# Gated linear plus sliding-window attention mixer, then product-key expert retrieval layer

A Trainium2 kernel in raw Bass, and a series of changes to it. Each change is traced through the code, then its result is given.

The kernel has two programs, each a block with one instruction stream per engine, ordered by semaphores that count tiles, heads or slots. `mixer_program` handles a sampled batch first and then eight tiles of 128 rows, mixing a gated linear recurrence with sliding-window attention, and stores each `mixT` to `mix_scratch`. `peer_program` projects each tile, and the Vector engine's `choose` picks the best 16 product keys for each of 8 heads, one tile ahead of the expert work. The 128 expert rows per token are gathered by the Pool queue into an eight-slot `ring`, dotted on Vector, weighted on Scalar and accumulated into the PSUM tensor `Y` by PE. `slot_free`, `top_done`, `y_free` and `yo_free` return slots, score banks, `Y` and `yo` to their producers.

## The inputs

The reference program's inputs, by name, type and shape:

~~~text
x_prompt: float32 [1, 1024, 1024]
x_sample: float32 [8, 1, 1024]
state_hgrn: float32 [1, 8, 4, 128, 128]
cache_k: float32 [1, 8, 128, 2, 64]
cache_v: float32 [1, 8, 128, 2, 64]
meta_tokens: float32 [16, 1024]
lb_logits: float32 [2, 512]
norm_mix: float32 [1, 1024]
w_in: float32 [1, 1024, 2816]
hgrn_norm: float32 [1, 4, 128]
attn_sink: float32 [1, 8]
w_out: float32 [1, 1024, 1024]
norm_ffn: float32 [1, 1024]
peer_wq: float32 [1, 1024, 2048]
peer_keys: float32 [1, 8, 2, 128, 128]
peer_u: float32 [1, 16384, 1024]
peer_v: float32 [1, 16384, 1024]
norm_final: float32 [1024]
~~~

## The kernel

This version passes the check below. Parts that the changes do not touch are left out, as marked.

~~~python
from contextlib import ExitStack
import numpy as np
import concourse.bass as bass
from concourse import mybir
F32 = mybir.dt.float32
U32 = mybir.dt.uint32
I32 = mybir.dt.int32
ALU = mybir.AluOpType
ACT = mybir.ActivationFunctionType
AX = mybir.AxisListType
P = 128
DM = 1024
KT = DM // P
NB = 8
META = 16
NS = 8
HH = 4
DK = 128
HW = HH * DK
SH = 8
KV = 2
HD = 64
GQ = SH // KV
WIN = 128
EPS = 1e-6
SCALE = HD ** -0.5
OFF_Q, OFF_F, OFF_I, OFF_G = 0, HW, 2 * HW, 3 * HW
OFF_AQ, OFF_AK = 4 * HW, 4 * HW + SH * HD
IN_W = OFF_AK + 2 * KV * HD
LEVELS = 7
GRAMS = LEVELS + 1
PH = 8
TOPK = 16
NKEY = 128
NEXP = NKEY * NKEY
SLOTS = PH * TOPK
RING = 8
DIAGS = 4
LOW = -3.0e38
def standalone(eng, idle):
    eng.sem_inc(idle, 1)
def mixer_program(nc, io):
    with ExitStack() as ctx:
        def sb(name, shape, dt=F32):
            return ctx.enter_context(nc.sbuf_tensor("a_" + name, shape, dt))
        def sem(name):
            return ctx.enter_context(nc.semaphore("a_" + name))
        def bank(name):
            return ctx.enter_context(nc.psum_tensor("a_" + name, [P, 512], F32))
# ... lines 50 to 111 left out
        OO, DS, OA = S0, S1, G1
        GB = [G0, G1]
# ... lines 114 to 123 left out
        S = {n: sem(n) for n in names}
        idle = S["idle"]
        NC_IN = 8
        NS_IN = 7
        block = ctx.enter_context(nc.Block())
        @block.sync
        def _(sp):
            sp.dma_start(xs[:], io["x_all"][0:P, :]).then_inc(x_in, 16)
            w = io["w_in"].rearrange("(k p) n -> p k n", p=P)
            for dst, src in ((ident[:], io["ident"]), (gmix[:], io["norm_mix"].broadcast_to([P, DM])),
# ... lines 134 to 138 left out
                             (sinkc[:], io["attn_sink"].rearrange("a h -> h a"))):
                with nc.allow_non_contiguous_dma(reason="a few small constants"):
                    sp.dma_start(dst, src).then_inc(c_in, 16)
            for lo, hi, s in ((OFF_Q, OFF_I, w_fq), (OFF_I, IN_W, w_rest)):
# ... lines 143 to 155 left out
            sp.dma_start(io["new_k_s"][:, WIN - 1, :], qkr[0:NS, 4, :, :].rearrange("p a c -> p (a c)")).then_inc(s_out, 16)
            sp.wait_ge(S["va_ready"], 1)
            sp.dma_start(io["new_v_s"][:, WIN - 1, :], va[0:NS, 1, :]).then_inc(s_out, 16)
            sp.wait_ge(S["sam_ready"], 1 + NS)
            sp.dma_start(io["new_state_s"].rearrange("n k v -> k n v"), s0[:]).then_inc(s_out, 16)
            sp.wait_ge(S["xn_ready"], 1)
            sp.dma_start(xs[:], io["x_all"][P:2 * P, :]).then_inc(x_in, 16)
            sp.wait_ge(S["xn_ready"], 2)
            sp.dma_start(xs[:], io["x_all"][2 * P:3 * P, :]).then_inc(x_in, 16)
            def loads(i, more):
                sp.wait_ge(S["xn_ready"], i + 3)
                sp.dma_start(rope[:], io["rope"][bass.ds((i + 1) * P, P), :].rearrange("p (a c) -> p a c", a=2)).then_inc(side_in, 16)
                sp.dma_start(wmask[:], io["wmask"][bass.ds(i * P, P), :]).then_inc(side_in, 16)
                if more:
                    sp.dma_start(xs[:], io["x_all"][bass.ds((i + 3) * P, P), :]).then_inc(x_in, 16)
            def store(t):
                sp.wait_ge(S["mixT_ready"], t + 1)
                sp.dma_start(io["mix_scratch"][bass.ds(t - 1, 1)].rearrange("a p k c -> (a p) k c"), mixT[:]).then_inc(mix_out, 16)
            loads(0, True)
            sp.wait_ge(S["mixT_ready"], 1)
            sp.dma_start(io["mix_scratch"][NB], mixT[:]).then_inc(mix_out, 16)
            with sp.Fori(1, NB - 1) as i:
                loads(i, True)
                store(i)
            loads(NB - 1, False)
            store(NB - 1)
            store(NB)
            sp.wait_ge(S["st_ready"], NB + 1)
            sp.dma_start(io["new_state_p"].rearrange("h p v -> p h v"), st[:]).then_inc(s_out, 16)
            sp.dma_start(io["new_k_p"], qkr[:, 4, :, :].rearrange("p a c -> p (a c)")).then_inc(s_out, 16)
            sp.dma_start(io["new_v_p"], va[:, 1, :]).then_inc(s_out, 16)
            sp.wait_ge(s_out, 16 * 8)
            sp.wait_ge(mix_out, 16 * (NB + 1))
            sp.wait_ge(x_in, 16 * (NB + 2))
        def sampled_pe(pe):
            pe.wait_ge(S["v_ready"], 1)
            pe.wait_ge(s_in, 16 * NS_IN)
            for b in range(NS):
                if b >= 2:
                    pe.wait_ge(S["sam_ready"], b)
                pe.matmul((G0, G1)[b % 2][:], sel[:, b, :], vv[0:NS, :], start=True, stop=True).then_inc(S["pe_sam"], 1)
            pe.wait_ge(S["sam_ready"], 1 + NS)
            for h in range(HH):
# ... lines 199 to 207 left out
            for b in range(NS):
                pe.matmul((G0, G1)[b // 4][0:SH, (b % 4) * P:(b % 4 + 1) * P], qbd[:, b, :], kcT[:, b, :], start=True, stop=True)
                m = pe.matmul(FB[0:SH, b:b + 1], qbd[:, b, :], kT[:, 1, b:b + 1], start=True, stop=True)
            m.then_inc(S["pe_sam"], 1)
# ... lines 212 to 228 left out
        def sampled_act(act, readout_norm):
            readout_norm(0, NS)
            act.wait_ge(S["pe_sam"], NS + 1)
            act.activation(kcT[:, 0:4, :], bank4(T0), ACT.Copy)
            act.activation(kcT[:, 4:8, :], bank4(T1), ACT.Copy).then_inc(S["act_sam"], 1)
            act.wait_ge(S["sam_ready"], 2 + NS)
            act.activation(sc, sc, ACT.Exp)
            act.activation(sx[:, 2, :], sx[:, 1, :], ACT.Exp, scale=-1.0, bias=sinkc[:]).then_inc(S["act_sam"], 1)
            act.wait_ge(S["pe_sam"], NS + 3)
            act.activation(pTs, T0[:, 0:NS * SH], ACT.Copy).then_inc(S["act_sam"], 1)
        def sampled_vector(v, mix_a):
            v.memset(qd[:], 0.0)
# ... lines 241 to 292 left out
            v.wait_ge(S["pe_mix"], 1)
            v.tensor_copy(mixT[:, 0:4, 0:NS], T1[:, 64:64 + 4 * NS].rearrange("p (k b) -> p k b", k=4)).then_inc(S["mixT_ready"], 1)
            v.drain()
            v.tensor_copy(sx[:, 0, :], sx[:, 1, :]).then_inc(S["mixa_ready"], 1)
        @block.tensor
        def _(pe):
# ... lines 299 to 329 left out
            def scores(t, n):
                if n == 0:
                    pe.wait_ge(S["qkT_ready"], t + 1)
                else:
                    pe.wait_ge(S["sm_ready"], 2 * (t - 1) + 1)
                for s, out in enumerate((S0, S1)):
                    for a in range(2):
                        lo = HD * s
                        m = pe.matmul(out[:, a * 256:(a + 1) * 256], qT[lo:lo + HD, 2 * n + a, :],
                                      kT[lo:lo + HD, :, :].rearrange("p a c -> p (a c)"), start=True, stop=True)
                m.then_inc(S["pe_S"], 1)
# ... lines 341 to 410 left out
            sampled_pe(pe)
            pe.wait_ge(S["mixT_ready"], 1)
            x_transposes(1)
            project_f(1)
# ... lines 415 to 419 left out
            project_g(1)
            def tile(t, behind, ahead):
                if ahead:
                    x_transposes(t + 1)
                pe.wait_ge(S["q_ready"], t + 1)
                gram(t, 0)
                if ahead:
                    pe.wait_ge(S["v_ready"], t + 1)
                    project_f(t + 1)
                if behind:
                    mix_transposes(t - 1)
                gram(t, 1)
                pe.wait_ge(S["mixT_ready"], t)
                qk_transposes(t)
                if ahead:
                    pe.wait_ge(S["gg_ready"], t + 1)
                    project_q(t + 1)
                gram(t, 2)
                gram(t, 3)
                scores(t, 0)
                if ahead:
                    project_aq(t + 1)
                gram(t, 4)
                gram(t, 5)
                scores(t, 1)
                if ahead:
                    project_akv(t + 1)
                gram(t, 6)
                gram(t, 7)
                if ahead:
                    project_v(t + 1)
                pe.wait_ge(S["m_ready"], t)
                state_products(t)
                readout(t)
                if ahead:
                    project_g(t + 1)
                for n in range(4):
                    p_transposes(t, n)
                values(t)
# ... lines 459 to 464 left out
        def _(act):
            def norm(t):
                act.wait_ge(x_in, 16 * t + 16)
                if not isinstance(t, int) or t > 0:
                    act.wait_ge(S["pe_xT"], t)
                act.activation(xn[:], xs[:], ACT.Square, accum_out=ss[:, 0:1])
                act.drain()
                act.activation(ss[:, 1:2], ss[:, 0:1], ACT.Ln, bias=EPS, scale=1.0 / DM)
                act.drain()
                act.activation(ss[:, 2:3], ss[:, 1:2], ACT.Exp, scale=-0.5).then_inc(S["r_ready"], 1)
                act.drain()
            def take_xT(t):
                act.wait_ge(S["pe_xT"], t + 1)
                act.activation(xT[:, 0:4, :], bank4(T0), ACT.Copy)
                act.activation(xT[:, 4:8, :], bank4(T1), ACT.Copy).then_inc(S["xT_ready"], 1)
                act.drain()
            def forget_exp(n):
# ... lines 482 to 506 left out
            def take_akv(n):
                act.wait_ge(S["pe_AKV"], n + 1)
                act.activation(qk[:, 4, :, :].rearrange("p s c -> p (s c)"), FB[:, 0:128], ACT.Copy)
                act.activation(vr[:], FB[:, 128:256], ACT.Copy).then_inc(S["qk_ready"], 1)
                act.drain()
            def take_qkT(t):
                act.wait_ge(S["pe_qkT"], t + 1)
                act.activation(qT[:], bank4(T0), ACT.Copy)
                act.activation(kT[:, 1, :], T1[:, 0:P], ACT.Copy).then_inc(S["qkT_ready"], 1)
                act.drain()
            def take_v(t):
                act.wait_ge(S["pe_V"], t + 1)
                act.activation(vv[:], FA[:], ACT.Copy).then_inc(S["v_ready"], 1)
                act.drain()
            def gate_exp(t):
# ... lines 522 to 524 left out
            def end_decay(t):
                act.wait_ge(S["kd_ready"], t + 1)
                act.activation(dd[:, 1], dd[:, 1], ACT.Exp).then_inc(S["ke_exp"], 1)
                act.wait_ge(S["pe_KET"], t + 1)
                act.activation(ket[:], bank4(T0), ACT.Copy).then_inc(S["ket_ready"], 1)
                act.drain()
            def softmax(t):
# ... lines 532 to 546 left out
            def take_pT(t, n):
                act.wait_ge(S["pe_PT"], 4 * (t - 1) + n + 1)
                act.activation(pT[:, 2 * n:2 * n + 2, :, :].rearrange("p h a c -> p (h a) c"),
                               bank4(T0 if n % 2 == 0 else T1), ACT.Copy).then_inc(S["pT_ready"], 1)
                act.drain()
            def take_mix(t):
                act.wait_ge(S["pe_mix"], t + 1)
                act.wait_ge(mix_out, 16 * t)
                act.activation(mixT[:, 0:4, :], bank4(T0), ACT.Copy)
                act.activation(mixT[:, 4:8, :], bank4(T1), ACT.Copy).then_inc(S["mixT_ready"], 1)
                act.drain()
            act.preload_act_table_set("natural_log_exp_and_others")
# ... lines 559 to 583 left out
            norm(2)
            def tile(t, behind, ahead):
                level_exp(t, 0)
                level_exp(t, 1)
                if ahead:
                    take_xT(t + 1)
                level_exp(t, 2)
                if ahead:
                    act.wait_ge(S["b_ready"], t)
                    forget_exp(t + 1)
                if behind:
                    take_mix(t - 1)
                take_qkT(t)
                level_exp(t, 3)
                if ahead:
                    forget_log(t + 1)
                level_exp(t, 4)
                decay(t)
                if ahead:
                    query_exp(t + 1)
                level_exp(t, 5)
                if ahead:
                    take_aq(t + 1)
                level_exp(t, 6)
                if ahead:
                    take_akv(t + 1)
                softmax(t)
                end_decay(t)
                if ahead:
                    norm(t + 2)
                readout_norm(t, P)
                if ahead:
                    take_v(t + 1)
                    gate_exp(t + 1)
                for n in range(4):
                    take_pT(t, n)
# ... lines 620 to 625 left out
        def _(v):
            def norm(t):
                v.wait_ge(S["r_ready"], t + 1)
                v.scalar_tensor_tensor(out=xn[:], in0=xs[:], scalar=ss[:, 2:3], in1=gmix[:], op0=ALU.mult,
                                       op1=ALU.mult).then_inc(S["xn_ready"], 1)
                v.drain()
# ... lines 632 to 647 left out
            def features(t):
                v.tensor_scalar(kk[:], ff[:], -1.0, 1.0, ALU.mult, ALU.add)
                v.tensor_tensor(qq[:], sq[:], qr[:], ALU.mult).then_inc(S["q_ready"], 1)
                v.drain()
            def take_values(t):
                v.wait_ge(S["qk_ready"], t + 1)
                v.tensor_copy(va[:, 1, :], vr[:]).then_inc(S["va_ready"], 1)
                v.drain()
# ... lines 656 to 664 left out
            def level_gap(t, g):
                bl, br, half = halves(bb[:], g)
                dl, dr, _ = halves(dd[:, g % 2], g)
                mid = bl[:, :, half - 1:half].broadcast_to([P, bl.shape[1], half])
                v.tensor_tensor(dl, mid, bl, ALU.subtract)
                v.tensor_tensor(dr, br, mid, ALU.subtract).then_inc(S["D_ready"], 1)
                v.drain()
            def level_operands(t, g):
                v.wait_ge(S["E_ready"], LEVELS * (t - 1) + g + 1)
                if g >= 2:
                    v.wait_ge(S["pe_gram"], GRAMS * (t - 1) + g - 1)
                el, er, _ = halves(dd[:, g % 2], g)
                kl, _, _ = halves(kk[:], g)
                _, qr, _ = halves(qq[:], g)
                ml, mr, _ = halves(mm[:, g % 2], g)
                v.tensor_tensor(ml, el, kl, ALU.mult)
                v.tensor_tensor(mr, er, qr, ALU.mult).then_inc(S["M_ready"], 1)
                v.drain()
            def level_take(t, g):
# ... lines 684 to 690 left out
                v.drain()
            def rotate(t):
                v.wait_ge(S["qk_ready"], t + 1)
                if not isinstance(t, int) or t > 0:
                    v.wait_ge(S["pe_mix"], t)
                v.wait_ge(side_in, 32 * t + 32)
                x = qk[:].rearrange("p j s c -> p (j s) c")
                lo, hi = x[:, :, 0:32], x[:, :, 32:64]
                o = qkr[:].rearrange("p j s c -> p (j s) c")
                cos, sin = (rope[:, a:a + 1, :].broadcast_to([P, 10, 32]) for a in (0, 1))
                v.tensor_tensor(rt[:, 0, :, 0:32], lo, cos, ALU.mult)
                v.tensor_tensor(rt[:, 0, :, 32:64], hi, cos, ALU.mult)
                v.tensor_tensor(rt[:, 1, :, 0:32], hi, sin, ALU.mult)
                v.tensor_tensor(rt[:, 1, :, 32:64], lo, sin, ALU.mult)
                v.drain()
                v.tensor_tensor(o[:, :, 0:32], rt[:, 0, :, 0:32], rt[:, 1, :, 0:32], ALU.subtract)
                v.tensor_tensor(o[:, :, 32:64], rt[:, 0, :, 32:64], rt[:, 1, :, 32:64], ALU.add).then_inc(S["rot_ready"], 1)
                v.drain()
# ... lines 709 to 737 left out
            def gate(t):
                v.wait_ge(S["eg_ready"], t + 1)
                v.tensor_scalar(gg[:, 1, :], gg[:, 0, :], 1.0, None, ALU.add)
                v.drain()
                v.reciprocal(gg[:, 0, :], gg[:, 1, :])
                v.drain()
                v.tensor_tensor(gg[:, 1, :], gg[:, 0, :], FB[:], ALU.mult)
                v.drain()
                v.tensor_tensor(gg[:, 1, :], gg[:, 1, :], gnorm[:], ALU.mult).then_inc(S["gg_ready"], 1)
                v.drain()
# ... lines 748 to 755 left out
            def mix_a(t, n):
# ... lines 757 to 762 left out
                v.drain()
            def mix_b(t):
                v.wait_ge(S["p_ready"], t)
                v.tensor_tensor(mx[:, 5, :], mx[:, 3, :], mx[:, 4, :], ALU.add)
                v.drain()
                v.reciprocal(mx[:, 0, :], mx[:, 5, :])
                v.drain()
                v.wait_ge(S["pe_Oa"], t)
                v.tensor_tensor(mixa.rearrange("p (h c) -> p h c", h=SH), OA[:].rearrange("p (h c) -> p h c", h=SH),
                                mx[:, 0, :].rearrange("p (h c) -> p h c", c=1).broadcast_to([P, SH, HD]), ALU.mult).then_inc(S["mixa_ready"], 1)
                v.tensor_copy(kT[:, 0, :], kT[:, 1, :])
                v.tensor_copy(va[:, 0, :], va[:, 1, :])
                v.drain()
# ... lines 776 to 790 left out
            features(0)
            take_values(0)
            v.wait_ge(S["lf_ready"], 1)
            v.memset(bb[:], 0.0)
# ... lines 795 to 799 left out
            end_gap(0)
            rotate(0)
            v.wait_ge(S["ke_exp"], 1)
            v.memset(dd[:, 0, :, 0:P - META], 0.0)
# ... lines 804 to 807 left out
            v.wait_ge(S["qkT_ready"], 1)
            v.tensor_copy(kT[:, 0, :], kT[:, 1, :])
            v.tensor_copy(va[:, 0, :], va[:, 1, :])
            sampled_vector(v, mix_a)
            norm(1)
            forget_gate(1)
            query_sigmoid(1)
            gate(1)
            norm(2)
            def tile(t, behind, ahead):
                features(t)
                cumulate(t)
                level_gap(t, 0)
                level_gap(t, 1)
                level_operands(t, 0)
                if behind:
                    mix_b(t - 1)
                take_values(t)
                level_gap(t, 2)
                level_operands(t, 1)
                level_take(t, 0)
                rotate(t)
                level_gap(t, 3)
                level_operands(t, 2)
                if ahead:
                    forget_gate(t + 1)
                level_take(t, 1)
                level_gap(t, 4)
                level_operands(t, 3)
                level_take(t, 2)
                mask_scores(t, 0)
                level_gap(t, 5)
                level_operands(t, 4)
                level_take(t, 3)
                level_gap(t, 6)
                if ahead:
                    query_sigmoid(t + 1)
                level_operands(t, 5)
                level_take(t, 4)
                mask_scores(t, 1)
                level_operands(t, 6)
                level_take(t, 5)
                row_max(t)
                end_gap(t)
                query_decay(t)
                level_take(t, 6)
                level_take(t, 7)
                end_keys(t)
                if ahead:
                    norm(t + 2)
                new_state(t)
                mix_a(t, P)
                if ahead:
                    gate(t + 1)
            tile(1, False, True)
            with v.Fori(2, NB) as t:
                tile(t, True, True)
            tile(NB, True, False)
            mix_b(NB)
def peer_program(nc, io):
    with ExitStack() as ctx:
        def sb(name, shape, dt=F32):
            return ctx.enter_context(nc.sbuf_tensor("b_" + name, shape, dt))
        def sem(name):
            return ctx.enter_context(nc.semaphore("b_" + name))
        def bank(name, n=1):
            return ctx.enter_context(nc.psum_tensor("b_" + name, [P, 512 * n], F32))
        w_out = sb("w_out", [P, KT, DM])
        wk = sb("wk", [P, KT, 2 * PH * NKEY])
        ring = sb("ring", [P, RING, 2 * DM])
        ident = sb("ident", [P, P])
        gffn = sb("gffn", [P, DM])
        gfin = sb("gfin", [P, DM])
        mixT = sb("mixT", [P, KT, P])
        hn = sb("hn", [P, DM])
        xbn = sb("xbn", [P, DM])
        xbT = sb("xbT", [P, KT, P])
        xbc = sb("xbc", [P, DM])
        yo = sb("yo", [P, DM])
        junk = sb("junk", [P, DM], mybir.dt.bfloat16)
        diag = sb("diag", [P, DIAGS, P])
        dots = sb("dots", [P, 2, TOPK])
        ge = sb("ge", [P, 2, TOPK])
        wt = sb("wt", [P, 2, TOPK])
        nrm = sb("nrm", [P, 6])
        tops = sb("tops", [P, 2, TOPK])
        topi = sb("topi", [P, 2, TOPK], U32)
        topf = sb("topf", [P, 2, TOPK])
        rest = sb("rest", [P, 256])
# ... lines 897 to 904 left out
        gate = sb("gate", [P, PH, TOPK])
        gsum = sb("gsum", [P, 2, PH])
        icur = sb("icur", [P, 2, TOPK], U32)
        gcur = sb("gcur", [P, 2, TOPK])
        sel = sb("sel", [NS, NS, P])
        ab_T = icur[:].rearrange("p a c -> p (a c)")[:, 0:NS]
        gate_T = gcur[:].rearrange("p a c -> p (a c)")[:, 0:NS]
        wd = hot[:].rearrange("p a b c -> p (a b c)")[:, 0:NS * NS]
        Y, O = bank("Y", 2), bank("O", 2)
        SC = [bank("SA"), bank("SB")]
        c_in, w_in, k_in = sem("c_in"), sem("w_in"), [sem(f"k_in{a}") for a in range(2)]
        mix_in, hn_in, y_out = sem("mix_in"), sem("hn_in"), sem("y_out")
        g_in = [sem(f"g_in{r}") for r in range(RING)]
        names = ("pe_wk wk_taken pe_op h_ready r_ready xb_ready pe_xbT xbT_ready pe_sc top_done idx_ready gate_ready "
                 "dot_done diag_ready slot_free pe_res y_free gd_ready ge_ready fr_ready y_ready xbc_ready "
                 "yo_free iT_ready pe_iT last_idx pe_xb last_dot last_ge last_w idle").split()
        S = {n: sem(n) for n in names}
        idle = S["idle"]
        NC_IN = 5
        PART = 32
        STEPS = SLOTS // PART
        block = ctx.enter_context(nc.Block())
        @block.sync
        def _(sp):
            sp.dma_start(ring[:, RING - 1, :], io["keys_T"]).then_inc(c_in, 16)
            for dst, src in ((ident[:], io["ident"]), (gffn[:], io["norm_ffn"].broadcast_to([P, DM])),
                             (gfin[:], io["norm_final"].broadcast_to([P, DM])), (sel[:], io["sel"].rearrange("p (b c) -> p b c", b=NS))):
                sp.dma_start(dst, src).then_inc(c_in, 16)
            for a in range(2):
                sp.dma_start(ring[:, a, 0:DM], io["wq_T"][a * P:(a + 1) * P, :]).then_inc(k_in[a], 16)
            with sp.Fori(1, PH) as h:
                for a in range(2):
                    sp.wait_ge(S["pe_wk"], 2 * h + a - 1)
                    sp.dma_start(ring[:, a, 0:DM], io["wq_T"][bass.ds((h * 2 + a) * P, P), :]).then_inc(k_in[a], 16)
            sp.dma_start(w_out[:], io["w_out"].rearrange("(k p) n -> p k n", p=P)).then_inc(w_in, 16)
            def load_mixed(n):
                if not isinstance(n, int):
                    sp.wait_ge(S["pe_op"], n)
                sp.dma_start(mixT[:], io["mix_scratch"][bass.ds(n, 1)].rearrange("a p k c -> (a p) k c")).then_inc(mix_in, 16)
            def load_input(n):
                if not isinstance(n, int) or n > 0:
                    sp.wait_ge(S["pe_res"], n)
                sp.dma_start(hn[:], io["x_all"][bass.ds((n + 1) * P, P), :]).then_inc(hn_in, 16)
            load_mixed(0)
            load_input(0)
            sp.wait_ge(S["pe_op"], 1)
            sp.dma_start(mixT[:], io["mix_scratch"][1]).then_inc(mix_in, 16)
            load_input(1)
            with sp.Fori(1, NB) as c:
                load_mixed(c + 1)
                sp.wait_ge(S["y_ready"], c)
                sp.dma_start(io["y_p"][bass.ds((c - 1) * P, P), :], yo[:]).then_inc(y_out, 16)
                load_input(c + 1)
                sp.wait_ge(y_out, 16 * c)
                sp.sem_inc(S["yo_free"], 1)
            sp.wait_ge(S["y_ready"], NB)
            sp.dma_start(io["y_p"][(NB - 1) * P:NB * P, :], yo[:]).then_inc(y_out, 16)
            sp.wait_ge(y_out, 16 * NB)
            sp.sem_inc(S["yo_free"], 1)
            sp.wait_ge(S["y_ready"], NB + 1)
            sp.dma_start(io["y_s"], yo[0:NS, :]).then_inc(y_out, 16)
            sp.wait_ge(y_out, 16 * (NB + 1))
        @block.gpsimd
        def _(pool):
            def gather(j, q):
                p, r = q // TOPK, q % RING
                if q % TOPK == 0:
                    pool.wait_ge(S["idx_ready"], 2 * j + p + 1)
                pool.wait_ge(S["slot_free"], PART * j + q + 1)
                standalone(pool, idle)
                pool.indirect_dma_start(ring[:, r, :], None, io["uv"],
                                        bass.IndirectOffsetOnAxis(ap=icur[:, p, q % TOPK:q % TOPK + 1], axis=0),
                                        bounds_check=NEXP - 1, oob_is_err=False).then_inc(g_in[r], 16)
            pool.iota(iota[:], [[1, TOPK]], base=0, channel_multiplier=0,
                      allow_small_or_imprecise_dtypes=True).then_inc(S["iT_ready"], 1)
            with pool.Fori(0, NB * STEPS) as j:
                for q in range(PART):
                    gather(j, q)
            pool.wait_ge(S["last_idx"], 1)
            pool.wait_ge(S["slot_free"], RING + NB * SLOTS)
            for b in range(NS):
                pool.indirect_dma_start(ring[:, b, :], None, io["uv"],
                                        bass.IndirectOffsetOnAxis(ap=ab_T[:, b:b + 1], axis=0),
                                        bounds_check=NEXP - 1, oob_is_err=False).then_inc(g_in[b], 16)
        @block.tensor
        def _(pe):
# ... lines 991 to 997 left out
            def out_projection(k):
                for a in range(2):
                    m = pe.matmul(O[:, a * 512:(a + 1) * 512], mixT[:, k, :], w_out[:, k, a * 512:(a + 1) * 512],
                                  start=(k == 0), stop=(k == KT - 1))
                if k == KT - 1:
                    m.then_inc(S["pe_op"], 1)
            def x_transposes(n):
                pe.wait_ge(S["xb_ready"], n + 1)
# ... lines 1006 to 1008 left out
            def scores(n, h, s):
                pe.wait_ge(S["xbT_ready"], n + 1)
                pe.wait_ge(S["top_done"], n * PH + h + 1)
                for k in range(KT):
                    m = pe.matmul(SC[s][:, 0:2 * NKEY], xbT[:, k, :], wk[:, k, bass.ds(h * 2 * NKEY, 2 * NKEY)],
                                  start=(k == 0), stop=(k == KT - 1))
                m.then_inc(S["pe_sc"], 1)
            def residual(c):
                pe.wait_ge(S["xb_ready"], c + 1)
                pe.wait_ge(S["y_free"], c + 1)
                for a in range(2):
                    m = pe.matmul(Y[:, a * 512:(a + 1) * 512], ident[:], hn[:, a * 512:(a + 1) * 512], start=True, stop=False,
                                  skip_group_check=True)
                m.then_inc(S["pe_res"], 1)
            def apply(j, q):
                pe.wait_ge(S["diag_ready"], PART * j + q + 1)
                for a in range(2):
                    m = pe.matmul(Y[:, a * 512:(a + 1) * 512], diag[:, q % DIAGS, :], ring[:, q % RING, DM + a * 512:DM + (a + 1) * 512],
                                  start=False, stop=False, skip_group_check=True)
                m.then_inc(S["slot_free"], 1)
            pe.sem_inc(S["slot_free"], RING)
            pe.sem_inc(S["y_free"], 1)
            pe.sem_inc(S["top_done"], 2)
            pe.wait_ge(c_in, 16 * NC_IN)
            pe.sem_inc(S["wk_taken"], 2)
            with pe.Fori(1, PH + 1) as h:
                for a in range(2):
                    key_weights(h, a)
            pe.wait_ge(w_in, 16)
            pe.wait_ge(mix_in, 16)
            pe.wait_ge(S["wk_taken"], 2 + 2 * PH)
            for k in range(KT):
                out_projection(k)
            x_transposes(0)
            with pe.Fori(0, PH // 2) as j:
                scores(0, 2 * j, 0)
                scores(0, 2 * j + 1, 1)
            with pe.Fori(0, NB) as c:
                residual(c)
                for q in range(PART):
                    if q == 1:
                        pe.wait_ge(mix_in, 16 * c + 32)
                    if 1 <= q <= KT:
                        out_projection(q - 1)
                    if q == 15:
                        x_transposes(c + 1)
                    if q == 18:
                        scores(c + 1, 0, 0)
                    if q == 25:
                        scores(c + 1, 1, 1)
                    apply(c * STEPS, q)
                with pe.Fori(1, STEPS) as j:
                    for q in range(PART):
                        if q == 2:
                            scores(c + 1, 2 * j, 0)
                        if q == 18:
                            scores(c + 1, 2 * j + 1, 1)
                        apply(c * STEPS + j, q)
            pe.wait_ge(S["iT_ready"], 2)
            pe.transpose(SC[0][:, 0:NS], rest[0:NS, 0:P], ident[0:NS, 0:NS])
            pe.transpose(SC[0][:, NS:2 * NS], gate[0:NS].rearrange("p h c -> p (h c)"), ident[0:NS, 0:NS]).then_inc(S["pe_iT"], 1)
            pe.wait_ge(S["y_free"], NB + 1)
            for a in range(2):
                pe.matmul(Y[0:NS, a * 512:(a + 1) * 512], ident[0:NS, 0:NS], hn[0:NS, a * 512:(a + 1) * 512], start=True, stop=False,
                          skip_group_check=True)
            for b in range(NS):
                if b >= 1:
                    pe.wait_ge(S["last_dot"], b)
                for a in range(2):
                    m = pe.matmul(O[:, a * 512:(a + 1) * 512], sel[:, b, :], xbn[0:NS, a * 512:(a + 1) * 512], start=True, stop=True)
                m.then_inc(S["pe_xb"], 1)
            pe.wait_ge(S["last_w"], 1)
# ... lines 1081 to 1086 left out
        def _(act):
            def norm(n):
                act.wait_ge(S["h_ready"], n + 1)
                act.wait_ge(S["xbc_ready"], n + 1)
                act.activation(xbn[:], hn[:], ACT.Square, accum_out=nrm[:, 0:1])
                act.drain()
                act.preload_act_table_set("natural_log_exp_and_others")
                act.activation(nrm[:, 1:2], nrm[:, 0:1], ACT.Ln, bias=EPS, scale=1.0 / DM)
                act.drain()
                act.activation(nrm[:, 2:3], nrm[:, 1:2], ACT.Exp, scale=-0.5).then_inc(S["r_ready"], 1)
            def take_xbT(n):
                act.wait_ge(S["pe_xbT"], n + 1)
                act.activation(xbT[:].rearrange("p k c -> p (k c)"), O[:], ACT.Copy).then_inc(S["xbT_ready"], 1)
            def weigh(j, q):
                p, k = q // TOPK, q % TOPK
# ... lines 1102 to 1105 left out
                act.drain()
                act.activation(wt[:, p, k:k + 1], ge[:, p, k:k + 1], ACT.Copy, scale=gcur[:, p, k:k + 1])
                act.drain()
                act.wait_ge(S["slot_free"], PART * j + q + 1 + RING - DIAGS)
                act.activation(diag[:, q % DIAGS, :], ident[:], ACT.Copy, scale=wt[:, p, k:k + 1]).then_inc(S["diag_ready"], 1)
            def gate_exp(n):
                act.preload_act_table_set("natural_log_exp_and_others")
                act.wait_ge(S["gd_ready"], n + 1)
                act.activation(gate[:], gate[:], ACT.Exp).then_inc(S["ge_ready"], 1)
            def final_norm(c, n):
                if isinstance(c, int):
                    act.wait_ge(S["slot_free"], SLOTS * NB + RING + 1)
                else:
                    act.wait_ge(S["slot_free"], SLOTS * c + SLOTS + RING)
                act.wait_ge(S["yo_free"], c + 1)
                act.activation(yo[0:n, :], Y[0:n, :], ACT.Copy).then_inc(S["y_free"], 1)
                act.drain()
                act.activation(junk[0:n, :], yo[0:n, :], ACT.Square, accum_out=nrm[0:n, 3:4])
                act.drain()
                act.preload_act_table_set("natural_log_exp_and_others")
                act.activation(nrm[0:n, 4:5], nrm[0:n, 3:4], ACT.Ln, bias=EPS, scale=1.0 / DM)
                act.drain()
                act.activation(nrm[0:n, 5:6], nrm[0:n, 4:5], ACT.Exp, scale=-0.5).then_inc(S["fr_ready"], 1)
            act.sem_inc(S["yo_free"], 1)
            with act.Fori(1, PH + 1) as h:
                for a in range(2):
                    act.wait_ge(S["pe_wk"], 2 * h + a - 1)
                    act.activation(wk[:, :, bass.ds((h * 2 + (a - 2)) * P, P)], (O, Y)[a][:].rearrange("p (k c) -> p k c", k=KT),
                                   ACT.Copy).then_inc(S["wk_taken"], 1)
            norm(0)
            take_xbT(0)
            gate_exp(0)
            with act.Fori(0, NB) as c:
                for q in range(PART):
                    if q == 11:
# ... lines 1141 to 1143 left out
                    weigh(c * STEPS, q)
                with act.Fori(1, STEPS) as j:
                    for q in range(PART):
                        weigh(c * STEPS + j, q)
                gate_exp(c + 1)
                final_norm(c, P)
            act.wait_ge(S["last_dot"], NS)
            act.activation(ge[:, 0, 0:NS], dots[:, 0, 0:NS], ACT.Gelu).then_inc(S["last_ge"], 1)
            final_norm(NB, NS)
        @block.vector
        def _(v):
            def add_residual(n):
                v.wait_ge(hn_in, 16 * n + 16)
                v.wait_ge(S["pe_op"], n + 1)
                v.tensor_tensor(hn[:], hn[:], O[:], ALU.add).then_inc(S["h_ready"], 1)
            def norm(n):
                v.wait_ge(S["r_ready"], n + 1)
                v.scalar_tensor_tensor(out=xbn[:], in0=hn[:], scalar=nrm[:, 2:3], in1=gffn[:], op0=ALU.mult,
                                       op1=ALU.mult).then_inc(S["xb_ready"], 1)
            def top16(vals, nums, src, width):
                tmp = rest[:, 0:width]
                v.max(vals[:, 0:8], src)
# ... lines 1166 to 1172 left out
                v.drain()
            def choose(n, h, s):
                v.wait_ge(S["pe_sc"], n * PH + h + 1)
                standalone(v, idle)
                for p in range(2):
                    top16(tops[:, p, :], topi[:, p, :], SC[s][:, p * NKEY:(p + 1) * NKEY], NKEY)
                v.tensor_copy(topf[:], topi[:]).then_inc(S["top_done"], 1)
                a0 = tops[:, 0, :].rearrange("p (a b) -> p a b", b=1).broadcast_to([P, TOPK, TOPK])
                v.tensor_tensor(cand[:], a0, tops[:, 1:2, :].broadcast_to([P, TOPK, TOPK]), ALU.add)
                v.drain()
                b16 = pick[:, 0, :]
                top16(b16, bc[:], cand[:].rearrange("p a b -> p (a b)"), TOPK * TOPK)
                v.tensor_copy(best[:, bass.ds(h, 1), :], pick[:, 0:1, :])
                v.tensor_scalar(ab[:, 0, :], bc[:], 4, None, ALU.logical_shift_right)
                v.tensor_scalar(ab[:, 1, :], bc[:], TOPK - 1, None, ALU.bitwise_and)
                v.drain()
                full = [P, 2, TOPK, TOPK]
                v.tensor_tensor(hot[:], ab[:].rearrange("p a (k i) -> p a k i", i=1).broadcast_to(full),
                                iota[:].rearrange("p (a k i) -> p a k i", a=1, k=1).broadcast_to(full), ALU.is_equal)
                v.drain()
                v.tensor_tensor(hot[:], hot[:], topf[:].rearrange("p a (k i) -> p a k i", k=1).broadcast_to(full), ALU.mult)
                v.drain()
                v.tensor_reduce(pick[:], hot[:], AX.X, ALU.add)
                v.drain()
                v.scalar_tensor_tensor(out=idx[:, bass.ds(h, 1), :], in0=pick[:, 0:1, :], scalar=float(NKEY), in1=pick[:, 1:2, :],
                                       op0=ALU.mult, op1=ALU.add)
                v.drain()
            def gates(n):
                v.tensor_tensor(gate[:], best[:], best[:, :, 0:1].broadcast_to([P, PH, TOPK]), ALU.subtract).then_inc(S["gd_ready"], 1)
                v.wait_ge(S["ge_ready"], n + 1)
                v.tensor_reduce(gsum[:, 0, :], gate[:], AX.X, ALU.add)
                v.drain()
                v.reciprocal(gsum[:, 1, :], gsum[:, 0, :])
                v.drain()
                v.tensor_tensor(gate[:], gate[:], gsum[:, 1, :].rearrange("p (h c) -> p h c", c=1).broadcast_to([P, PH, TOPK]), ALU.mult)
                v.drain()
            def next_indices(h, p):
                v.tensor_copy(icur[:, p:p + 1, :], idx[:, bass.ds(h, 1), :]).then_inc(S["idx_ready"], 1)
            def next_gates(h, p):
                v.tensor_copy(gcur[:, p:p + 1, :], gate[:, bass.ds(h, 1), :]).then_inc(S["gate_ready"], 1)
            def dot(j, q):
                r = q % RING
                v.wait_ge(g_in[r], (PART // RING * j + q // RING + 1) * 16)
                v.tensor_tensor_reduce(ring[:, r, 0:DM], ring[:, r, 0:DM], xbc[:], 1.0, 0.0, ALU.mult, ALU.add,
                                       dots[:, q // TOPK, q % TOPK:q % TOPK + 1]).then_inc(S["dot_done"], 1)
            def final_scale(c, n):
                v.wait_ge(S["fr_ready"], c + 1)
                v.scalar_tensor_tensor(out=yo[0:n, :], in0=yo[0:n, :], scalar=nrm[0:n, 5:6], in1=gfin[0:n, :], op0=ALU.mult,
                                       op1=ALU.mult).then_inc(S["y_ready"], 1)
            v.wait_ge(c_in, 16 * NC_IN)
            v.wait_ge(S["iT_ready"], 1)
            v.tensor_copy(gsum[:, 0, :], ident[:, 0:PH]).then_inc(S["xbc_ready"], 1)
            add_residual(0)
            norm(0)
            with v.Fori(0, PH // 2) as j:
                for s in range(2):
                    choose(0, 2 * j + s, s)
            gates(0)
            next_indices(0, 0)
            with v.Fori(0, NB) as c:
# ... lines 1233 to 1237 left out
                for q in range(PART):
                    if q == 16:
                        next_indices(2, 0)
                        next_gates(1, 1)
                        v.drain()
                    dot(c * STEPS, q)
                    if q == 9:
                        add_residual(c + 1)
                    if q == 12:
                        norm(c + 1)
                    if q == 22:
                        choose(c + 1, 0, 0)
                    if q == 29:
                        choose(c + 1, 1, 1)
                with v.Fori(1, STEPS) as j:
                    for q in range(PART):
                        if q == 0:
                            next_indices(2 * j + 1, 1)
                            next_gates(2 * j, 0)
                            v.drain()
                        if q == 16:
                            next_indices((2 * j + 2) % PH, 0)
                            next_gates(2 * j + 1, 1)
                            v.drain()
                        dot(c * STEPS + j, q)
                        if q == 7:
                            choose(c + 1, 2 * j, 0)
                        if q == 23:
                            choose(c + 1, 2 * j + 1, 1)
                gates(c + 1)
                final_scale(c, P)
            v.tensor_copy(rest[0:NS, 0:P], idx[0:NS].rearrange("p h c -> p (h c)")).then_inc(S["iT_ready"], 1)
            v.memset(wd, 0.0)
            v.wait_ge(S["pe_iT"], 1)
            v.tensor_copy(ab_T, SC[0][:, 0:NS])
            v.drain()
            v.tensor_copy(gate_T, SC[0][:, NS:2 * NS]).then_inc(S["last_idx"], 1)
            for b in range(NS):
# ... lines 1276 to 1335 left out
OUTS = {
# ... lines 1337 to 1339 left out
def program(nc, arrays, debug=False):
    io = {n: nc.dram_tensor(n, a.shape, mybir.dt.from_np(a.dtype), kind="ExternalInput").ap() for n, a in arrays.items()}
    io |= {n: nc.dram_tensor(n, s, F32, kind="ExternalOutput").ap() for n, s in OUTS.items()}
    scratch = {"kind": "ExternalOutput"} if debug else {}
    io["mix_scratch"] = nc.dram_tensor("mix_scratch", [NB + 1, P, KT, P], F32, **scratch).ap()
# ... lines 1345 to 1358 left out
~~~

## The check

Each version is built for the chip and then run in the instruction-level simulator with its race detector on. The run must end, and the outputs must be finite and agree with the reference within bounds. A version can fail by a data race (a PSUM bank conflict among them), a semaphore race, a deadlock, NaN or inf, wrong values, a read of memory that it has not written, or a refusal by the build. The simulator fills memory that was never written with NaN and refuses most reads of bytes that still belong to an earlier tile.

## Change 1, to the kernel above

~~~diff
--- before.py
+++ after.py
@@ -1245,10 +1245,9 @@
                         add_residual(c + 1)
                     if q == 12:
                         norm(c + 1)
-                    if q == 22:
+                    if q == 23:
                         choose(c + 1, 0, 0)
-                    if q == 29:
-                        choose(c + 1, 1, 1)
+                choose(c + 1, 1, 1)
                 with v.Fori(1, STEPS) as j:
                     for q in range(PART):
                         if q == 0:
@@ -1260,10 +1259,9 @@
                             next_gates(2 * j + 1, 1)
                             v.drain()
                         dot(c * STEPS + j, q)
-                        if q == 7:
+                        if q == 15:
                             choose(c + 1, 2 * j, 0)
-                        if q == 23:
-                            choose(c + 1, 2 * j + 1, 1)
+                    choose(c + 1, 2 * j + 1, 1)
                 gates(c + 1)
                 final_scale(c, P)
             v.tensor_copy(rest[0:NS, 0:P], idx[0:NS].rearrange("p h c -> p (h c)")).then_inc(S["iT_ready"], 1)
~~~

The change moves the Vector engine's calls of `choose` later in each step, the odd-numbered ones to after the last `dot`. Two things are to be checked: whether every `top_done` count that `scores` waits for is reached without a `dot` that itself depends on that wait, and whether each row of `idx` is copied by `next_indices` before `choose` rewrites it, and rewritten before its next-tile copy.

`top_done` starts at 2, each `choose` adds 1, and `scores(n, h, s)` waits for `n * PH + h + 1`. `scores(c + 1, 0, 0)` and `scores(c + 1, 1, 1)` want 8c+9 and 8c+10; the 8(c+1) calls for tiles up to c have left 8c+10 before step 0 starts. In step j the pair wants 8c+2j+9 and 8c+2j+10, which needs the calls through head 2j-1, the last two in step j-1. The last follows `dot` 31 there, whose gather needs, beyond its indices, only the apply eight slots back, 23 of that same step. `choose` itself needs `scores` placed before applies 2 and 18 (18 and 25 in step 0). Nothing closes on itself.

Rows 2, 4 and 6 are copied at `q == 16` of steps 0, 1 and 2 and rewritten after `dot` 15 of the next step. Rows 3, 5 and 7 are copied at `q == 0` and rewritten after that step's `dot` 31. Row 1 is rewritten when step 0's gathers have landed. Row 0, rewritten in step 0, is copied at `q == 16` of step 3.

Verdict: it passes the check.

Result: the version passed the check.

## Change 2, to the kernel above

~~~diff
--- before.py
+++ after.py
@@ -1217,8 +1217,10 @@
                                        dots[:, q // TOPK, q % TOPK:q % TOPK + 1]).then_inc(S["dot_done"], 1)
             def final_scale(c, n):
                 v.wait_ge(S["fr_ready"], c + 1)
-                v.scalar_tensor_tensor(out=yo[0:n, :], in0=yo[0:n, :], scalar=nrm[0:n, 5:6], in1=gfin[0:n, :], op0=ALU.mult,
+                v.scalar_tensor_tensor(out=yo[0:n, :], in0=Y[0:n, :], scalar=nrm[0:n, 5:6], in1=gfin[0:n, :], op0=ALU.mult,
                                        op1=ALU.mult).then_inc(S["y_ready"], 1)
+                v.drain()
+                v.tensor_copy(gsum[:, 0, :], gsum[:, 1, :]).then_inc(S["y_free"], 1)
             v.wait_ge(c_in, 16 * NC_IN)
             v.wait_ge(S["iT_ready"], 1)
             v.tensor_copy(gsum[:, 0, :], ident[:, 0:PH]).then_inc(S["xbc_ready"], 1)
~~~

The change makes `final_scale` read `Y` instead of `yo` and adds a `gsum` copy that increments `y_free`, beside the increment already in `final_norm`. Two things are to be checked: whether the added `gsum` copy can complete only after `scalar_tensor_tensor` has finished reading `Y`, and whether the `y_free` count that `residual` waits for is reached only after that read.

In `final_scale` the `scalar_tensor_tensor` reads `Y`, `v.drain()` follows, and only then comes the `gsum` copy with its increment. The drain empties the Vector pipeline, so this increment does come after the read.

`final_norm` keeps `.then_inc(S["y_free"], 1)` on its copy of `Y` into `yo`. PE's own `sem_inc` makes `y_free` 1, so the copy for tile 0 makes it 2. `residual(1)` wants 2, and its other wait, `xb_ready` at 2, was met by `norm(c + 1)` at `q == 12`. PE may therefore write both banks of `Y` with `start=True` once Scalar's copy ends. Vector must still wait for `fr_ready`, which comes after a Square, a Ln and an Exp, and reads `Y` afterwards. No semaphore orders that read against the matmul.

The Trainium skill's page "PSUM — Partial Sum Buffer" says the hardware does not arbitrate such accesses. A second fault, two increments per tile, would free `Y` too early for `residual(2)`; `residual(1)` is met first.

Verdict: it fails with a data race.

Result: the version failed with a data race.

~~~text
PsumBankConflict: PSUM bank conflict (core 0): DVE READ(b_Y) and the earlier PE WRITE(b_Y) both use PSUM bank 0, partitions 0-31, and nothing orders them: the earlier instruction is PE instruction #2429 and engine DVE is only synchronized with PE instructions through #2428. Two engines may not access one 2048-byte PSUM bank within the same 32-partition quadrant at the same time, reads included and whether or not their bytes overlap (here partitions 0-127 on PE and 0-127 on DVE): the bank is one single-ported RAM per partition and the hardware does not arbitrate. On trn2 the NEFF runs to completion and NRT reports TRAINIUM_NC_ERROR_TYPE_PSUM_COLLISION (NRT_EXEC_COMPLETED_WITH_ERR, code 1004), a colliding read can return corrupted data and a colliding Activation or DVE write is mostly dropped; measured for every pairing of a PE write, an Activation read or write and a DVE read or write in one block, clean across quadrants and across banks. Order the two with a semaphore wait, or put them on different banks. (neuron-cc's scheduler fences such pairs, in a pass concourse does not run; Tile serializes the accesses to each PSUM bank.)
[cut]
~~~

## Change 3, to the kernel above

~~~diff
--- before.py
+++ after.py
@@ -913,7 +913,7 @@
         Y, O = bank("Y", 2), bank("O", 2)
         SC = [bank("SA"), bank("SB")]
         c_in, w_in, k_in = sem("c_in"), sem("w_in"), [sem(f"k_in{a}") for a in range(2)]
-        mix_in, hn_in, y_out = sem("mix_in"), sem("hn_in"), sem("y_out")
+        prep_in, y_out = sem("prep_in"), sem("y_out")
         g_in = [sem(f"g_in{r}") for r in range(RING)]
         names = ("pe_wk wk_taken pe_op h_ready r_ready xb_ready pe_xbT xbT_ready pe_sc top_done idx_ready gate_ready "
                  "dot_done diag_ready slot_free pe_res y_free gd_ready ge_ready fr_ready y_ready xbc_ready "
@@ -937,30 +937,20 @@
                     sp.wait_ge(S["pe_wk"], 2 * h + a - 1)
                     sp.dma_start(ring[:, a, 0:DM], io["wq_T"][bass.ds((h * 2 + a) * P, P), :]).then_inc(k_in[a], 16)
             sp.dma_start(w_out[:], io["w_out"].rearrange("(k p) n -> p k n", p=P)).then_inc(w_in, 16)
-            def load_mixed(n):
+            def prepare(n):
                 if not isinstance(n, int):
                     sp.wait_ge(S["pe_op"], n)
-                sp.dma_start(mixT[:], io["mix_scratch"][bass.ds(n, 1)].rearrange("a p k c -> (a p) k c")).then_inc(mix_in, 16)
-            def load_input(n):
-                if not isinstance(n, int) or n > 0:
+                sp.dma_start(mixT[:], io["mix_scratch"][bass.ds(n, 1)].rearrange("a p k c -> (a p) k c")).then_inc(prep_in, 16)
+                if not isinstance(n, int):
                     sp.wait_ge(S["pe_res"], n)
-                sp.dma_start(hn[:], io["x_all"][bass.ds((n + 1) * P, P), :]).then_inc(hn_in, 16)
-            load_mixed(0)
-            load_input(0)
-            sp.wait_ge(S["pe_op"], 1)
-            sp.dma_start(mixT[:], io["mix_scratch"][1]).then_inc(mix_in, 16)
-            load_input(1)
-            with sp.Fori(1, NB) as c:
-                load_mixed(c + 1)
-                sp.wait_ge(S["y_ready"], c)
-                sp.dma_start(io["y_p"][bass.ds((c - 1) * P, P), :], yo[:]).then_inc(y_out, 16)
-                load_input(c + 1)
-                sp.wait_ge(y_out, 16 * c)
+                sp.dma_start(hn[:], io["x_all"][bass.ds((n + 1) * P, P), :]).then_inc(prep_in, 16)
+            prepare(0)
+            with sp.Fori(0, NB) as c:
+                prepare(c + 1)
+                sp.wait_ge(S["y_ready"], c + 1)
+                sp.dma_start(io["y_p"][bass.ds(c * P, P), :], yo[:]).then_inc(y_out, 16)
+                sp.wait_ge(y_out, 16 * c + 16)
                 sp.sem_inc(S["yo_free"], 1)
-            sp.wait_ge(S["y_ready"], NB)
-            sp.dma_start(io["y_p"][(NB - 1) * P:NB * P, :], yo[:]).then_inc(y_out, 16)
-            sp.wait_ge(y_out, 16 * NB)
-            sp.sem_inc(S["yo_free"], 1)
             sp.wait_ge(S["y_ready"], NB + 1)
             sp.dma_start(io["y_s"], yo[0:NS, :]).then_inc(y_out, 16)
             sp.wait_ge(y_out, 16 * (NB + 1))
@@ -1035,7 +1025,7 @@
                 for a in range(2):
                     key_weights(h, a)
             pe.wait_ge(w_in, 16)
-            pe.wait_ge(mix_in, 16)
+            pe.wait_ge(prep_in, 32)
             pe.wait_ge(S["wk_taken"], 2 + 2 * PH)
             for k in range(KT):
                 out_projection(k)
@@ -1046,8 +1036,8 @@
             with pe.Fori(0, NB) as c:
                 residual(c)
                 for q in range(PART):
-                    if q == 1:
-                        pe.wait_ge(mix_in, 16 * c + 32)
+                    if q == 0:
+                        pe.wait_ge(prep_in, 32 * c + 64)
                     if 1 <= q <= KT:
                         out_projection(q - 1)
                     if q == 15:
@@ -1153,7 +1143,7 @@
         @block.vector
         def _(v):
             def add_residual(n):
-                v.wait_ge(hn_in, 16 * n + 16)
+                v.wait_ge(prep_in, 32 * n + 32)
                 v.wait_ge(S["pe_op"], n + 1)
                 v.tensor_tensor(hn[:], hn[:], O[:], ALU.add).then_inc(S["h_ready"], 1)
             def norm(n):
~~~

The change merges `load_mixed` and `load_input` into `prepare`, counts both loads on `prep_in`, and folds the peeled stores of `yo` into one loop. Two things are to be checked: whether each `prep_in` count can be reached only when the awaited loads of `mixT` and `hn` have both landed, and whether the sync queue's waits in the new order can always be met.

Each `prepare` adds 32 to `prep_in`, 16 for `mixT` and 16 for `hn`. PE first waits for 32, and `prepare(1)` cannot issue until `pe_op` is 1, which follows that wait. In tile c PE and `add_residual(c + 1)` wait for 32c+64, the total of `prepare(0)` to `prepare(c + 1)`; the next load needs `pe_op` at c+2, reached by `out_projection` after PE's wait. The Trainium skill's page "DMA: Bandwidth & Descriptors" warns that a later DMA can fill an earlier count. Here each awaited count is reached before any later load is issued, so both loads have landed.

In iteration c the sync queue waits for `pe_op` at c+1, given before PE's tile c, then `pe_res` at c+1, given by `residual(c)`, which stands ahead of PE's wait at `q == 0`. `y_ready` at c+1 comes from `final_scale(c)`, which needs tile c's applies and `yo_free` at c+1, that is 1 plus c stores. `residual(c + 1)` needs none of the later loads. All these waits can be met.

Verdict: it passes the check.

Result: the version passed the check.

## Change 4, on top of change 3

~~~diff
--- before.py
+++ after.py
@@ -884,7 +884,6 @@
         xbT = sb("xbT", [P, KT, P])
         xbc = sb("xbc", [P, DM])
         yo = sb("yo", [P, DM])
-        junk = sb("junk", [P, DM], mybir.dt.bfloat16)
         diag = sb("diag", [P, DIAGS, P])
         dots = sb("dots", [P, 2, TOPK])
         ge = sb("ge", [P, 2, TOPK])
@@ -1044,7 +1043,7 @@
                         x_transposes(c + 1)
                     if q == 18:
                         scores(c + 1, 0, 0)
-                    if q == 25:
+                    if q == 26:
                         scores(c + 1, 1, 1)
                     apply(c * STEPS, q)
                 with pe.Fori(1, STEPS) as j:
@@ -1108,9 +1107,7 @@
                 else:
                     act.wait_ge(S["slot_free"], SLOTS * c + SLOTS + RING)
                 act.wait_ge(S["yo_free"], c + 1)
-                act.activation(yo[0:n, :], Y[0:n, :], ACT.Copy).then_inc(S["y_free"], 1)
-                act.drain()
-                act.activation(junk[0:n, :], yo[0:n, :], ACT.Square, accum_out=nrm[0:n, 3:4])
+                act.activation(yo[0:n, :], Y[0:n, :], ACT.Square, accum_out=nrm[0:n, 3:4])
                 act.drain()
                 act.preload_act_table_set("natural_log_exp_and_others")
                 act.activation(nrm[0:n, 4:5], nrm[0:n, 3:4], ACT.Ln, bias=EPS, scale=1.0 / DM)
@@ -1207,8 +1204,10 @@
                                        dots[:, q // TOPK, q % TOPK:q % TOPK + 1]).then_inc(S["dot_done"], 1)
             def final_scale(c, n):
                 v.wait_ge(S["fr_ready"], c + 1)
-                v.scalar_tensor_tensor(out=yo[0:n, :], in0=yo[0:n, :], scalar=nrm[0:n, 5:6], in1=gfin[0:n, :], op0=ALU.mult,
+                v.scalar_tensor_tensor(out=yo[0:n, :], in0=Y[0:n, :], scalar=nrm[0:n, 5:6], in1=gfin[0:n, :], op0=ALU.mult,
                                        op1=ALU.mult).then_inc(S["y_ready"], 1)
+                v.drain()
+                v.tensor_copy(gsum[:, 0, :], gsum[:, 1, :]).then_inc(S["y_free"], 1)
             v.wait_ge(c_in, 16 * NC_IN)
             v.wait_ge(S["iT_ready"], 1)
             v.tensor_copy(gsum[:, 0, :], ident[:, 0:PH]).then_inc(S["xbc_ready"], 1)
~~~

The change drops `junk`, squares `Y` straight into `yo`, lets `final_scale` read `Y` and increment `y_free`, and moves one `scores` call to `q == 26`. Two things are to be checked: whether `y_free` lets PE overwrite `Y` only after both engines have read it, and whether PE reaches the moved `scores` while the Vector engine waits in `choose` at `q == 29`.

`y_free` is 1 from PE's `sem_inc`, and the only increment per tile now sits on the `gsum` copy in `final_scale`. `residual(c + 1)` wants c+2, and the last tile's matmuls want `NB + 1` = 9, which is 1 plus eight calls. Scalar's Square of `Y` is followed by `act.drain()`, Ln and Exp, and only the Exp raises `fr_ready`. Vector waits for that, reads `Y`, drains, and then copies `gsum`. The Trainium skill's page "PSUM — Partial Sum Buffer" says a drain waits for the engine to go fully idle. So both reads precede the increment, and the same chain orders the two writes of `yo`. `final_scale(c)` needs no PE work beyond tile c's applies, so PE's wait closes no circle.

`choose(c + 1, 1, 1)` stands after `dot` 29 and wants `pe_sc` at 8c+10. To reach `q == 26` PE needs applies 0 to 25, whose dots are done and whose second half of gates was copied at `q == 16`. The moved `scores` wants `top_done` at 8c+10, which is 2 plus the 8(c+1) calls through tile c, and `xbT_ready` was already met at `q == 18`.

Verdict: it passes the check.

Result: the version passed the check.

## Change 5, on top of change 4

~~~diff
--- before.py
+++ after.py
@@ -162,24 +162,19 @@
             sp.dma_start(xs[:], io["x_all"][P:2 * P, :]).then_inc(x_in, 16)
             sp.wait_ge(S["xn_ready"], 2)
             sp.dma_start(xs[:], io["x_all"][2 * P:3 * P, :]).then_inc(x_in, 16)
-            def loads(i, more):
+            sp.wait_ge(S["mixT_ready"], 1)
+            sp.dma_start(io["mix_scratch"][NB], mixT[:]).then_inc(mix_out, 16)
+            def around(i, more):
                 sp.wait_ge(S["xn_ready"], i + 3)
                 sp.dma_start(rope[:], io["rope"][bass.ds((i + 1) * P, P), :].rearrange("p (a c) -> p a c", a=2)).then_inc(side_in, 16)
                 sp.dma_start(wmask[:], io["wmask"][bass.ds(i * P, P), :]).then_inc(side_in, 16)
                 if more:
                     sp.dma_start(xs[:], io["x_all"][bass.ds((i + 3) * P, P), :]).then_inc(x_in, 16)
-            def store(t):
-                sp.wait_ge(S["mixT_ready"], t + 1)
-                sp.dma_start(io["mix_scratch"][bass.ds(t - 1, 1)].rearrange("a p k c -> (a p) k c"), mixT[:]).then_inc(mix_out, 16)
-            loads(0, True)
-            sp.wait_ge(S["mixT_ready"], 1)
-            sp.dma_start(io["mix_scratch"][NB], mixT[:]).then_inc(mix_out, 16)
-            with sp.Fori(1, NB - 1) as i:
-                loads(i, True)
-                store(i)
-            loads(NB - 1, False)
-            store(NB - 1)
-            store(NB)
+                sp.wait_ge(S["mixT_ready"], i + 2)
+                sp.dma_start(io["mix_scratch"][bass.ds(i, 1)].rearrange("a p k c -> (a p) k c"), mixT[:]).then_inc(mix_out, 16)
+            with sp.Fori(0, NB - 1) as i:
+                around(i, True)
+            around(NB - 1, False)
             sp.wait_ge(S["st_ready"], NB + 1)
             sp.dma_start(io["new_state_p"].rearrange("h p v -> p h v"), st[:]).then_inc(s_out, 16)
             sp.dma_start(io["new_k_p"], qkr[:, 4, :, :].rearrange("p a c -> p (a c)")).then_inc(s_out, 16)
@@ -1234,10 +1229,9 @@
                         add_residual(c + 1)
                     if q == 12:
                         norm(c + 1)
-                    if q == 22:
+                    if q == 23:
                         choose(c + 1, 0, 0)
-                    if q == 29:
-                        choose(c + 1, 1, 1)
+                choose(c + 1, 1, 1)
                 with v.Fori(1, STEPS) as j:
                     for q in range(PART):
                         if q == 0:
@@ -1249,10 +1243,9 @@
                             next_gates(2 * j + 1, 1)
                             v.drain()
                         dot(c * STEPS + j, q)
-                        if q == 7:
+                        if q == 15:
                             choose(c + 1, 2 * j, 0)
-                        if q == 23:
-                            choose(c + 1, 2 * j + 1, 1)
+                    choose(c + 1, 2 * j + 1, 1)
                 gates(c + 1)
                 final_scale(c, P)
             v.tensor_copy(rest[0:NS, 0:P], idx[0:NS].rearrange("p h c -> p (h c)")).then_inc(S["iT_ready"], 1)
~~~

The change merges `loads` and `store` into `around`, which stores one tile later in each iteration, and moves the `choose` calls later. Two things are to be checked: whether `mixT_ready` reaches `i + 2` using only the `rope`, `wmask` and `xs` loads issued by then, and whether each `top_done` count awaited by `scores` is reached without a `dot` that depends on that wait.

`mixT_ready` is 1 after the sampled rows, and `take_mix(i + 1)` makes it i+2. For i up to 6, Scalar calls it in tile i+2 before `take_qkT`, PE calls `mix_transposes(i + 1)` in tile i+2 after `gram(t, 0)`, and Vector calls `mix_b(i + 1)` there ahead of `rotate(i + 2)`. `norm(i + 3)`, done in tile i+1, used the `xs` of `around(i)`. The loads of `around(i + 1)` serve `rotate(i + 2)` and `norm(i + 4)`, both behind those calls; after the loads of `around(NB - 1)` none is left to issue. `take_mix(i + 1)` also wants `mix_out` at 16(i+1), which is the sampled store plus the i stores of earlier iterations.

`top_done` is 2 plus the finished `choose` calls. Step 0's two `scores` want 8c+9 and 8c+10, reached when tile c's eight heads are done, before its first `dot`. In step j they want 8c+2j+9 and 8c+2j+10, which needs heads through 2j-1. The last of these follows `dot` 31 of step j-1, whose gather needs apply 23 of that step. Its own `scores` stands at `q == 18`, or 26 in step 0, before step j. No wait depends on itself.

Verdict: it passes the check.

Result: the version passed the check.

## Change 6, on top of change 4

~~~diff
--- before.py
+++ after.py
@@ -162,24 +162,19 @@
             sp.dma_start(xs[:], io["x_all"][P:2 * P, :]).then_inc(x_in, 16)
             sp.wait_ge(S["xn_ready"], 2)
             sp.dma_start(xs[:], io["x_all"][2 * P:3 * P, :]).then_inc(x_in, 16)
-            def loads(i, more):
+            sp.wait_ge(S["mixT_ready"], 1)
+            sp.dma_start(io["mix_scratch"][NB], mixT[:]).then_inc(mix_out, 16)
+            def around(i, more):
                 sp.wait_ge(S["xn_ready"], i + 3)
                 sp.dma_start(rope[:], io["rope"][bass.ds((i + 1) * P, P), :].rearrange("p (a c) -> p a c", a=2)).then_inc(side_in, 16)
                 sp.dma_start(wmask[:], io["wmask"][bass.ds(i * P, P), :]).then_inc(side_in, 16)
                 if more:
                     sp.dma_start(xs[:], io["x_all"][bass.ds((i + 3) * P, P), :]).then_inc(x_in, 16)
-            def store(t):
-                sp.wait_ge(S["mixT_ready"], t + 1)
-                sp.dma_start(io["mix_scratch"][bass.ds(t - 1, 1)].rearrange("a p k c -> (a p) k c"), mixT[:]).then_inc(mix_out, 16)
-            loads(0, True)
-            sp.wait_ge(S["mixT_ready"], 1)
-            sp.dma_start(io["mix_scratch"][NB], mixT[:]).then_inc(mix_out, 16)
-            with sp.Fori(1, NB - 1) as i:
-                loads(i, True)
-                store(i)
-            loads(NB - 1, False)
-            store(NB - 1)
-            store(NB)
+                sp.wait_ge(S["mixT_ready"], i + 2)
+                sp.dma_start(io["mix_scratch"][bass.ds(i, 1)].rearrange("a p k c -> (a p) k c"), mixT[:]).then_inc(mix_out, 16)
+            with sp.Fori(0, NB - 1) as i:
+                around(i, True)
+            around(NB - 1, False)
             sp.wait_ge(S["st_ready"], NB + 1)
             sp.dma_start(io["new_state_p"].rearrange("h p v -> p h v"), st[:]).then_inc(s_out, 16)
             sp.dma_start(io["new_k_p"], qkr[:, 4, :, :].rearrange("p a c -> p (a c)")).then_inc(s_out, 16)
@@ -1204,10 +1199,8 @@
                                        dots[:, q // TOPK, q % TOPK:q % TOPK + 1]).then_inc(S["dot_done"], 1)
             def final_scale(c, n):
                 v.wait_ge(S["fr_ready"], c + 1)
-                v.scalar_tensor_tensor(out=yo[0:n, :], in0=Y[0:n, :], scalar=nrm[0:n, 5:6], in1=gfin[0:n, :], op0=ALU.mult,
+                v.scalar_tensor_tensor(out=yo[0:n, :], in0=yo[0:n, :], scalar=nrm[0:n, 5:6], in1=gfin[0:n, :], op0=ALU.mult,
                                        op1=ALU.mult).then_inc(S["y_ready"], 1)
-                v.drain()
-                v.tensor_copy(gsum[:, 0, :], gsum[:, 1, :]).then_inc(S["y_free"], 1)
             v.wait_ge(c_in, 16 * NC_IN)
             v.wait_ge(S["iT_ready"], 1)
             v.tensor_copy(gsum[:, 0, :], ident[:, 0:PH]).then_inc(S["xbc_ready"], 1)
@@ -1234,10 +1227,9 @@
                         add_residual(c + 1)
                     if q == 12:
                         norm(c + 1)
-                    if q == 22:
+                    if q == 23:
                         choose(c + 1, 0, 0)
-                    if q == 29:
-                        choose(c + 1, 1, 1)
+                choose(c + 1, 1, 1)
                 with v.Fori(1, STEPS) as j:
                     for q in range(PART):
                         if q == 0:
@@ -1249,10 +1241,9 @@
                             next_gates(2 * j + 1, 1)
                             v.drain()
                         dot(c * STEPS + j, q)
-                        if q == 7:
+                        if q == 15:
                             choose(c + 1, 2 * j, 0)
-                        if q == 23:
-                            choose(c + 1, 2 * j + 1, 1)
+                    choose(c + 1, 2 * j + 1, 1)
                 gates(c + 1)
                 final_scale(c, P)
             v.tensor_copy(rest[0:NS, 0:P], idx[0:NS].rearrange("p h c -> p (h c)")).then_inc(S["iT_ready"], 1)
~~~

The change merges `loads` and `store` into `around`, moves the `choose` calls later, and makes `final_scale` read `yo` again without its `gsum` copy and `y_free` increment. Two things are to be checked: whether `yo` holds the unscaled values of `Y` when `final_scale` reads it, and whether `y_free` reaches every count that `residual` and the last tile's matmuls wait for.

In the version it starts from, `final_norm` runs `act.activation(yo[0:n, :], Y[0:n, :], ACT.Square, accum_out=nrm[0:n, 3:4])`, and the diff leaves that line alone. `final_scale` waits for `fr_ready`, raised after it, so it would scale the squares of `Y`. That fault shows only when outputs are compared, after the run has ended.

`pe.sem_inc(S["y_free"], 1)` gives 1. The increment per tile sat on the `gsum` copy, now deleted, and the starting version had already taken it off `final_norm`. `residual(0)` wants 1 and passes; tile 0's 128 applies bring `slot_free` to 8 + 128 = 136, so that tile finishes. `residual(1)` wants 2, and PE parks before tile 1's first apply.

`slot_free` stays at 136. Pool gathers slots 128 to 135 and parks at slot 136, which wants 137. Vector's `dot` for slot 136 waits for an eighteenth gather into `ring` slot 0 after seventeen. Scalar's `weigh` for slot 132 wants `slot_free` at 137. The sync queue parks on `pe_res` at 2. Each now waits on PE, and PE on a deleted increment.

Verdict: it deadlocks.

Result: the version deadlocked.

~~~text
DeadlockException: Deadlock detected!
simulate(): machine quiescent with 19 timeline(s) still parked — deadlock:
  The program has branches, so an instruction said to be still to come may never run.
  Core 0: PE is stuck at I-3003 (Matmult, kernel.py:1004): b_y_free (Sem195) is 1 and must be >= 2. Everything found on this core that adds to it has run; PE I-2778 (EventSemaphore) is the last in program order.
  Core 0: DVE is stuck at I-4467 (CustomDveAnt, kernel.py:1198): b_g_in0 (Sem171) is 272
~~~
